# A change to a kernel

A Trainium2 kernel in raw Bass. Each change is traced through the code before it is run; then its result is given, and at the end why.

## The inputs

From the reference program:

~~~python
D_MODEL = 2048
BATCH = 1
SEQ = 256
DEPTH = 1
BLOCK = 128
N_BRANCH = 4
BRANCH_W = D_MODEL // 4
A_HEADS = 4
A_HD = BRANCH_W // (2 * A_HEADS)
B_WIDTH = BRANCH_W
B_BLOCKS = 8
B_CONV = 4
B_C = 8.0
C_HEADS = 4
C_HD = BRANCH_W // C_HEADS
D_HEADS = 8
D_KV = 2
D_GROUP = D_HEADS // D_KV
D_HD = BRANCH_W // D_HEADS
WINDOW = 128
D_FF = -(-8 * D_MODEL // (3 * 256)) * 256
IN_SIZES = (
    2 * A_HEADS * A_HD, 2 * A_HEADS * A_HD, 2 * A_HEADS * A_HD,
    B_WIDTH, B_WIDTH,
    C_HEADS * C_HD, C_HEADS * C_HD, C_HEADS * C_HD, C_HEADS,
    D_HEADS * D_HD, D_KV * D_HD, D_KV * D_HD,
    N_BRANCH * D_MODEL,
)
IN_COLS = sum(IN_SIZES)
RMS_EPS = 1e-6
NEG_INF = -1e30
BLK = 128
EPS = 1e-6
NEG = -1e30
TINY = 1e-30
FORCE = 1e4
A_DILATIONS = (1, 4, 16)
A_WINDOWS = (128, 512, 2048)
A_GROUPS = 3
A_HD_2 = 128
B_HEADS = 16
B_KV = 2
B_REP = B_HEADS // B_KV
B_HD = 64
CMP_LEN = 32
CMP_STRIDE = 16
CMP_HIDDEN = 128
SLC_LEN = 64
N_SEL = 16
WIN = 512
N_BRANCH_2 = 2
def setup_inputs(seed=0):
    out = dict(first_inputs(seed))
    for name, value in second_inputs(seed + 1).items():
        if name != "x":
            out[name + "_2"] = value
    return out
def setup_inputs(seed=0):
    import zlib
    import numpy as np
    out = dict(_drawn_inputs(seed))
    spreads = {}
    factors = {'b_gate': 5.916,
     'diff_lk1': 2.735,
     'diff_lq2': 2.823,
     'diff_subln': 3.683,
     'lru_ba': 8.0,
     'lru_bx': 8.0,
     'swa_sinks': 8.0,
     'norm_ffn': 2.813,
     'norm_mix_2': 6.435,
     'pe_cmp_k_2': 8.0,
     'norm_x_2': 8.0,
     'norm_mem_2': 8.0,
     'norm_ffn_2': 34.68,
     'norm_final_2': 32.313}
    for name, (base, spread) in spreads.items():
        noise = np.random.default_rng([zlib.crc32(name.encode()), seed]).standard_normal(out[name].shape)
        drawn = base * np.exp(spread * noise) if base else spread * noise
        out[name] = jnp.asarray(drawn.astype(out[name].dtype))
    for name, factor in factors.items():
        out[name] = (out[name] * factor).astype(out[name].dtype)
    return out
~~~

## The kernel

This version passes the check below. Parts that the changes do not touch are left out, as marked.

~~~python
from contextlib import ExitStack, contextmanager
from collections import defaultdict
import math
import numpy as np
import concourse.bass as bass
from concourse import mybir
F32 = mybir.dt.float32
BF16 = mybir.dt.bfloat16
F32R = mybir.dt.float32r
I32 = mybir.dt.int32
U32 = mybir.dt.uint32
ALU = mybir.AluOpType
ACT = mybir.ActivationFunctionType
AX = mybir.AxisListType
P = 128
D = 2048
T = 256
KC = D // P
# ... lines 19 to 24 left out
HW = D // 2
BRANCHES = 4
# ... lines 27 to 43 left out
A_Q, A_K, A_V, B_X, B_G, C_Q, C_K, C_V, D_Q, D_K, D_V, GATES = 0, 4, 8, 12, 16, 20, 24, 28, 32, 36, 37, 38
Q2, K2, V2, BQ2, BKV2, GATES2 = 0, 12, 24, 36, 44, 50
def weight_stream():
    full = D
    s = []
    def rows(name, tensor, at, n):
        s.append((name + "_a", 1, [(tensor, at + k, 0, full) for k in range(2)]))
        if n > 4:
# ... lines 52 to 62 stand in the diff
    s.append(("dil", 1, [("w_in_2", b + 4 * g + h, 0, full) for h in range(4) for g in range(3) for b in (V2, Q2, K2)]))
    s.append(("nsa_kv", 1, [("w_in_2", BKV2 + k, 0, full) for k in (0, 1, 3, 2, 5, 4)]))
    s.append(("nsa", 1, [("w_in_2", BQ2 + pair, 0, full) for pair in range(8)]))
# ... lines 66 to 72 left out
    for half in range(2):
# ... lines 74 to 77 left out
class Counts:
    def __init__(self, engine, sems, found):
        self.engine, self.sems, self.found = engine, sems, found
# ... lines 81 to 83 left out
    def at(self, key, more=0):
        v = self.n[key] + more
        per = self.per.get(key, 0)
        return v if self.turn is None or not per else self.turn * per + v
    def up(self, key):
        self.n[key] += 1
        self.last = key
        return self.sems[key], 1
    def next(self, key, unit=1):
        self.n["got " + key] += 1
        v = self.at("got " + key)
        return self.sems[key], v * unit
    def own(self):
        return self.sems[self.last], self.at(self.last)
    @contextmanager
    def loop(self, name, eng, turns):
# ... lines 100 to 168 left out
def build(nc, dram, out):
# ... lines 170 to 173 left out
    with ctx:
        S = {}
        def sem(*keys):
            for key in keys:
                S[key] = ctx.enter_context(nc.semaphore(key))
# ... lines 179 to 185 stand in the diff
        sem("scored", "exped", "normed", "gate_ready", "gate_free", "conv_ready", "small_hi", "small_lo")
        sem("lru_exp", "lru_m", "lru_s", "lsm_a", "lsm_b", "lsm_c", "cum_ready")
        sem("a_ms", "a_sd", "a_y", "cmp_in", "cmp_hid", "cmp_s", "kv_ready")
        sem("top_m", "top_e", "idx_ready", "lr_ready", "er_ready", "oh_ready", "g_stored", "w1_free", "lam_a", "lam_b", "masks_free", "out_ready", "y_ready", "xkh_ready", "xkl_ready", "kv2_ready")
# ... lines 190 to 196 left out
        ps = ctx.enter_context(nc.psum_tensor("ps", [P, 8, 512], F32))
# ... lines 198 to 201 left out
        xh, xl = x2[:, :, 0, :], x2[:, :, 1, :]
        raw = sb("raw", [P, RING, D])
        wh = sb("wh", [P, 4, HW], F32R)
        wl = sb("wl", [P, 4, HW], F32R)
# ... lines 206 to 216 left out
        small = sb("small", [P, 64])
# ... lines 218 to 222 left out
        def at(name, kb, shape, dt=F32):
            size = int(np.prod(shape[1:])) * (2 if dt == BF16 else 4)
            assert kb * 1024 + size <= arena_bytes, (name, kb, size, arena_bytes)
            return nc.alloc_sbuf_tensor_at(name, shape, dt, offset=arena0 + int(kb * 1024))
        y2 = at("y2", 0, [P, 16, 2, T], F32R)
        yh, yl = y2[:, :, 0, :], y2[:, :, 1, :]
# ... lines 229 to 235 left out
        tt = at("tt", 56, [P, 4, T])
# ... lines 237 to 239 left out
        qs = at("qs", 48, [P, 3, T])
        ks = at("ks", 51, [P, 3, T])
        vs = at("vs", 54, [P, 6, 2, P])
        nd2 = at("nd2", 60, [P, 3, 2, T])
        triu = at("triu", 66, [P, 2, T])
# ... lines 245 to 247 left out
        vt = at("vt", 80, [P, T])
        cumq = at("cumq", 70.25, [P, 32])
# ... lines 250 to 254 left out
        small_h = at("small_h", 76, [P, KC * 48], F32R)
        small_l = at("small_l", 79, [P, KC * 48], F32R)
        w1v = [at(f"w1v{q}", (12, 28, 50, 56)[q], [P, 8, P]) for q in range(4)]
        narrow = at("narrow", 69, [P, T])
# ... lines 259 to 263 left out
        w2 = at("w2", 74, [P, 2, P])
        hid_c = at("hid_c", 66.25, [P, 2, 16])
        sc = at("sc", 67, [P, 2, 2, 16])
# ... lines 267 to 272 stand in the diff
        hidT = at("hidT", 0, [P, FT, T])
        gt2 = at("gt2", 48, [P, 2, T])
        memT = at("memT", 0, [P, KC, T])
# ... lines 276 to 303 left out
        def p_col(name, j=0, n=1):
            o, w = PARAMS[name]
            return par[:, o + j:o + j + n]
        def p_dyn(name, j):
            o, w = PARAMS[name]
            return par[:, bass.ds(j + o, 1)]
        def one(ap3):
# ... lines 311 to 316 stand in the diff
            bank = (b + 2) % 4
            eng.wait_ge(S[f"full_{'va'[half]}{2 + bank}"], i * 2 + (route_base[half][bank] + (b + 2) // 4))
        block = ctx.enter_context(nc.Block())
        @block.sync
        def _(sp):
# ... lines 322 to 329 left out
            def send(chunk, turn, ordinal, slot):
                tensor, first, step, width = chunk
# ... lines 332 to 337 left out
                sp.dma_start(raw[:, slot, 0:width], src).then_inc(S[f"land{slot}"], 16)
# ... lines 339 to 353 left out
        def _(pe):
            k = Counts("PE", S, found)
            mm = nc.tensor.matmul
            fresh = []
            def reserve(*banks):
                for b in banks:
                    for e in "av":
                        key = f"full_{e}{b}"
                        if k.held.get(key, 0) != k.n[key]:
                            hold(pe, S[f"free_{e}{b}"], k.at(key))
                            k.held[key] = k.n[key]
# ... lines 365 to 373 left out
            def begin(ins, first):
                if first:
                    ins.then_inc(*k.up("begun"))
            def quarter(kc):
                if fresh and kc % 4 == 0:
# ... lines 379 to 385 stand in the diff
                        quarter(kc)
                        c = slice(kc % 8 * P, (kc % 8 + 1) * P)
                        begin(mm(o, wh[:, j, c], xh[:, kc, :], start=kc == 0, stop=False), kc % 8 == 0)
# ... lines 389 to 393 left out
                m.then_inc(*k.up(f"full_{reader}{b}"))
                fresh.clear()
            def turn_V(taken, b):
                reserve(taken, b)
                for i in range(2):
                    m = nc.tensor.transpose(ps[:, b, i * P:(i + 1) * P], vt[:, i * P:(i + 1) * P], ident[:])
# ... lines 400 to 417 stand in the diff
                for t0 in range(0, KC, 8):
                    j = high()
# ... lines 420 to 433 left out
            def residual(name, n):
# ... lines 435 to 443 left out
            def sum_squares():
                reserve(0)
                for q in range(4):
                    pe.wait_ge(*k.next("sq_ready"))
                    for kc in range(4 * q, 4 * q + 4):
                        m = mm(ps[:, 0, 0:T], ones[:], tmp[:, kc, :], start=kc == 0, stop=kc == KC - 1)
# ... lines 450 to 464 stand in the diff
                                            ident[0:width, 0:width])
                m.then_inc(*k.up(f"full_{reader}{b}"))
            def staged(*banks):
                reserve(*banks)
            def qk(b, q, key, lo=0, hi=P, more=None):
                reserve(b)
                for i in range(2):
                    o = ps[:, b, i * T:(i + 1) * T]
                    m = mm(o, q[lo:hi, i * P:(i + 1) * P], key[lo:hi, :], start=True, stop=more is None)
                    if more is not None:
                        m = more(o)
                m.then_inc(*k.up(f"full_v{b}"))
# ... lines 477 to 484 left out
            def pv_T(o, v, m, first, last):
                mm(o, v(0), pt[:, m, 0:T], start=first, stop=False, skip_group_check=True)
                return mm(o[:, P:T], v(1), pt[:, m, T:T + P], start=False, stop=last, skip_group_check=True)
# ... lines 488 to 490 left out
            for ct in range(4):
# ... lines 492 to 495 left out
                    pe.wait_ge(S["gates_in"], 16)
                for gate in range(2):
# ... lines 498 to 589 stand in the diff
            marks["ffn"] = k.n["full_v4"], k.n["full_v5"]
            with k.loop("ffn", pe, FT // 2):
# ... lines 592 to 599 left out
            def dil_finish(hh):
# ... lines 601 to 606 left out
                m.then_inc(*k.up("full_v6"))
            for h in range(4):
                for g in range(3):
# ... lines 610 to 617 left out
                    qk(2 + g, qs[:, g], ks[:, g])
            dil_finish(1)
            for j in range(6):
# ... lines 621 to 627 stand in the diff
                if kv == 0:
                    pe.wait_ge(S["small_in"], 32)
# ... lines 630 to 646 left out
                m.then_inc(*k.up("full_v7"))
            def nsa_finish(g):
# ... lines 649 to 664 left out
                m.then_inc(*k.up("full_v6"))
            pe.wait_ge(*k.next("kv2_ready"))
            for pair in range(8):
# ... lines 668 to 676 left out
                for hh in range(2):
# ... lines 678 to 680 left out
                    m.then_inc(*k.up(f"full_v{6 + hh}"))
# ... lines 682 to 684 left out
            pe.wait_ge(S["y_ready"], k.n["got y_ready"])
            marks["mix2"] = k.n["full_v5"]
            with k.loop("mix2", pe, KC // 4):
# ... lines 688 to 694 stand in the diff
            for h in range(4):
                tile_T(0)
# ... lines 697 to 700 left out
            def cross_finish(h):
# ... lines 702 to 708 left out
                mm(o[:, 0:P], vx[:, h, 1, :], pt[:, 0, T + P:2 * T], start=False, stop=True,
                   skip_group_check=True).then_inc(*k.up("full_v6"))
# ... lines 711 to 770 left out
        def _(act):
            k = Counts("ACT", S, found)
            f = nc.scalar.activation
            def own():
                act.wait_ge(*k.own())
            def take(b):
                act.wait_ge(S[f"full_a{b}"], k.at(f"free_a{b}", 1))
            def flag(key):
                own()
                f(small[:, 60:61], ones[:, 0:1], ACT.Copy).then_inc(*k.up(key))
            def half(free=False, width=HW):
                u = k.n["hi"]
                ring = u // 2 % RING
                if u % 2 == 0:
                    act.wait_ge(*k.next(f"land{ring}", 16))
                if not free and u >= 4:
                    hold(act, S["begun"], k.at("hi", -2))
                c = u % 2 * HW
                f(wh[:, u % 4, 0:width], raw[:, ring, c:c + width], ACT.Copy).then_inc(*k.up("hi"))
# ... lines 790 to 798 stand in the diff
                act.wait_ge(S[f"full_v{b}"], count)
                half(True)
            def xsplit(src, n, begun):
                x = k.n["xkh_ready"] % 2
                hold(act, S["begun"], begun)
                f(xkh[:, x, :], dyn(src, n), ACT.Copy).then_inc(*k.up("xkh_ready"))
            def residual(src, name, n, more=True):
# ... lines 806 to 833 left out
            def evac(b, dst, scale=None):
                take(b)
                src = ps[:, b, 0:T]
                if scale is None:
                    f(dst, src, ACT.Copy).then_inc(*k.up(f"free_a{b}"))
                else:
                    f(dst, src, ACT.Copy, scale=scale).then_inc(*k.up(f"free_a{b}"))
            def flat(t):
                return t.rearrange("p a b -> p (a b)")
            def exps(maps, joint=False):
                for m in maps:
                    for i in range(2):
                        bias = nmax[:, i:i + 1] if joint else nmax[:, 2 * m + i:2 * m + i + 1]
                        ins = f(pr[:, m, i, :], pr[:, m, i, :], ACT.Exp, bias=bias,
                                accum_out=ssum[:, 2 * m + i:2 * m + i + 1])
                        last = m == maps[-1] and i == 1
                        ins.then_inc(*k.up("exped" if last else "act"))
            def probs_out(maps, n_blocks=3):
                for m in maps:
                    take(2 + m)
                    w = n_blocks * P
                    f(pt[:, m, 0:w], ps[:, 2 + m, 0:w], ACT.Copy).then_inc(*k.up(f"free_a{2 + m}"))
# ... lines 856 to 860 left out
            f(small[:, 4:8], p_col("lambda", 0, 4), ACT.Abs).then_inc(*k.up("act"))
            own()
            f(small[:, 4:8], small[:, 4:8], ACT.Exp, scale=-1.0).then_inc(*k.up("lam_a"))
            act.wait_ge(*k.next("lam_b"))
            f(small[:, 4:8], small[:, 4:8], ACT.Ln).then_inc(*k.up("lam_a"))
            act.wait_ge(*k.next("lam_b"))
            f(small[:, 50:52], small[:, 48:50], ACT.Exp).then_inc(*k.up("lam_a"))
            for ct in range(4):
# ... lines 869 to 871 left out
                for b, dst, bias in ((2, rr, "ba"), (3, ii, "bx")):
                    take(b)
                    f(dst[:, ct, :], ps[:, b, 0:T], ACT.Sigmoid, bias=p_col(bias, ct)).then_inc(*k.up(f"free_a{b}"))
            act.wait_ge(*k.next("lam_b"))
            own()
            for ct in range(4):
                f(aa[:, ct, :], rr[:, ct, :], ACT.Exp, scale=small[:, ct:ct + 1]).then_inc(*k.up("act"))
            for ct in range(4):
                f(tt[:, ct, :], rr[:, ct, :], ACT.Tanh, scale=small[:, 8 + ct:9 + ct])\
# ... lines 881 to 927 stand in the diff
                for h in range(2):
                    last = f(ks[64 * h:64 * h + 64, 1 + g, :], ps[64 * g:64 * g + 64, 0, 0:T], ACT.Copy)
# ... lines 930 to 958 stand in the diff
                for n in range(2):
                    done(n)
                    f(gt2[:, n, :], ps[:, n, 0:T], ACT.Silu).then_inc(*k.up(f"free_a{n}"))
# ... lines 962 to 967 left out
            for h in range(4):
# ... lines 969 to 979 left out
                act.wait_ge(*k.next("scored"))
                exps([0, 1, 2], joint=True)
            probs_out([0, 1, 2])
            def spread(b, dst):
                for g in range(2):
                    for h in range(2):
                        last = f(dst[64 * h:64 * h + 64, g, :], ps[64 * g:64 * g + 64, b, 0:T], ACT.Copy)
                        last.then_inc(*k.up(f"free_a{b}" if g + h == 2 else "act"))
# ... lines 988 to 1093 left out
        def _(dve):
            k = Counts("DVE", S, found)
            v = nc.vector
            def own():
                dve.wait_ge(*k.own())
            def take(b):
                dve.wait_ge(S[f"full_v{b}"], k.at(f"free_v{b}", 1))
            def flag(key):
                own()
                v.memset(small[:, 63:64], 0.0).then_inc(*k.up(key))
            def step(ins):
                ins.then_inc(*k.up("dve"))
                own()
            def half(width=HW):
                u = k.n["lo"]
                ring = u // 2 % RING
                if u % 2 == 0:
                    dve.wait_ge(*k.next(f"land{ring}", 16))
                dve.wait_ge(S["hi"], k.at("lo", 1))
                c = u % 2 * HW
                v.tensor_tensor(wl[:, u % 4, 0:width], raw[:, ring, c:c + width], wh[:, u % 4, 0:width].bitcast(F32),
                                ALU.subtract).then_inc(*k.up("lo"))
            def split(width=HW):
                half()
                half(width)
# ... lines 1119 to 1123 left out
            def residual(src, name, n, more=True):
# ... lines 1125 to 1183 left out
            def take_y(b, n, lo=0):
                take(b)
                src = ps[:, b, 0:T]
                step(v.tensor_copy(dyn(yh, n), src))
                v.tensor_tensor(dyn(yl, n), src, dyn(yh, n).bitcast(F32), ALU.subtract).then_inc(*k.up(f"free_v{b}"))
                flag("y_ready")
# ... lines 1190 to 1212 left out
            for ct in range(4):
# ... lines 1214 to 1223 left out
                v.scalar_tensor_tensor(xc[:, ct, :], x3[0], p_col("conv_w", ct), xc[:, ct, :],
                                       ALU.mult, ALU.add).then_inc(*k.up("conv_ready"))
# ... lines 1226 to 1231 left out
            v.scalar_tensor_tensor(rr[:], rr[:], 1.0, tt[:], ALU.add, ALU.mult).then_inc(*k.up("lru_m"))
            dve.wait_ge(*k.next("lru_s"))
            step(v.tensor_tensor(ii[:], ii[:], rr[:], ALU.mult))
            for ct in range(4):
                v.tensor_tensor_scan(xc[:, ct, :], aa[:, ct, :], ii[:, ct, :], 0.0, ALU.mult,
                                     ALU.add).then_inc(*k.up("dve"))
            own()
            step(v.tensor_tensor(tt[:], gg[:], xc[:], ALU.mult))
            step(v.tensor_copy(yh[:, 4:8, :], tt[:]))
# ... lines 1241 to 1246 stand in the diff
                own()
                for i in range(2):
                    step(v.tensor_tensor_reduce(mscr[:], ysb[:, i, :], ysb[:, i, :], 1.0, 0.0, ALU.mult,
                                                ALU.add, small[:, 54 + i:55 + i]))
                v.tensor_scalar(small[:, 54:56], small[:, 54:56], 1.0 / P, EPS, ALU.mult,
                                ALU.add).then_inc(*k.up("a_ms"))
                dve.wait_ge(*k.next("a_sd"))
                step(v.reciprocal(small[:, 56:58], small[:, 54:56]))
# ... lines 1255 to 1323 stand in the diff
                own()
                for m in range(2):
# ... lines 1326 to 1337 stand in the diff
                for n in range(n_gates):
                    o = dyn(mixT, j) if n == 0 else mtmp[:]
                    take(banks[n])
                    v.tensor_tensor(o, ps[:, banks[n], 0:T], gt[:, 4 * (jj % 2) + n, :],
                                    ALU.mult).then_inc(*k.up(f"free_v{banks[n]}"))
# ... lines 1343 to 1354 stand in the diff
                for n in range(2):
                    split()
                    split()
                    dve.wait_ge(*k.next("gate_ready"))
                    take(4 + n)
                    v.tensor_tensor(dyn(hidT, i * 2 + n), ps[:, 4 + n, 0:T], gt2[:, n, :],
                                    ALU.mult).then_inc(*k.up(f"free_v{4 + n}"))
# ... lines 1362 to 1631 left out
        def _(pool):
# ... lines 1633 to 1678 left out
            for half in range(2):
                with k.loop(f"route{half}", pool, 4) as i:
                    for b in range(8):
# ... lines 1682 to 1684 left out
                        for part in range(2):
                            g.tensor_tensor(oh_g[:, b % 2, part], row, gate_parts[:, part, tok].unsqueeze(2)
                                            .to_broadcast([P, 8, HALF]), ALU.mult).then_inc(*k.up("lr_ready"))
# ... lines 1688 to 1694 left out
def layout(x):
    x = {k: np.asarray(v) for k, v in x.items()}
    w_in, w_in2 = x["w_in"][0], x["w_in_2"][0]
    cf, bg = 4096, 6400
    arrays = {
        "x": _feature_major(x["x"][0]),
# ... lines 1701 to 1707 stand in the diff
        "w_ffn_down": x["w_ffn_down"][0].reshape(FT, P, D),
        "w_in_2": _tiles(np.concatenate([w_in2[:, :bg], w_in2[:, bg + 48:]], axis=1)),
# ... lines 1710 to 1739 left out
    parts = {
# ... lines 1741 to 1765 left out
~~~

## The check

Each version is built for the chip and then run in the instruction-level simulator with its race detector on. The run must end, and the outputs must be finite and agree with the reference within bounds. A version can fail by a data race, a semaphore race, a deadlock, NaN or inf, wrong values, a read of memory that it has not written, or a refusal by the build. The simulator fills memory that was never written with NaN and refuses most reads of bytes that still belong to an earlier tile.

## Change 1, to the kernel above

~~~diff
--- before.py
+++ after.py
@@ -52,11 +52,15 @@
             s.append((name, n // 4 - 1, [(tensor, at + 2 + k, 4, full) for k in range(4)]))
         s.append((name + "_z", 1, [(tensor, at + n - 2 + k, 0, full) for k in range(2)]))
     s.append(("lru", 1, [("w_in", B_X + ct + 4 * g, 0, full) for ct in range(4) for g in range(2)]))
-    s.append(("diff", 1, [("w_in", b + h, 0, full) for h in range(4) for b in (A_V, A_Q, A_K)]))
-    s.append(("fox", 1, [("w_in", b + h, 0, full) for h in range(4) for b in (C_V, C_Q, C_K)]))
-    s.append(("swa", 1, [("w_in", b, 0, full) for b in (D_K, D_V, D_Q, D_Q + 1, D_Q + 2, D_Q + 3)]))
-    s.append(("mix", KC // 4, [x for jj in range(4) for x in
-              [("w_in", GATES + KC * n + jj, 4, full) for n in range(4)] + [("w_branch", jj, 4, full)]]))
+    def fill(n, q):
+        return [("w_in", GATES + KC * n + 4 * q + t, 0, full) for t in range(4)] + [("w_branch", 4 * n + q, 0, full)]
+    s.append(("diff", 1, [x for h in range(4) for x in
+              [("w_in", b + h, 0, full) for b in (A_V, A_Q, A_K)] + fill(1, h)]))
+    s.append(("fox", 1, [x for h in range(4) for x in
+              [("w_in", b + h, 0, full) for b in (C_V, C_Q, C_K)] + fill(0, h)]))
+    s.append(("swa", 1, [("w_in", b, 0, full) for b in (D_K, D_V)] +
+              [x for p in range(4) for x in [("w_in", D_Q + p, 0, full)] + fill(2, p)]))
+    s.append(("mix", 1, [x for q in range(4) for x in fill(3, q)]))
     rows("out", "w_out", 0, KC)
     s.append(("ffn", FT // 2, [(w, k, 2, full) for k in range(2) for w in ("w_ffn_gate", "w_ffn_up")]))
     rows("down", "w_ffn_down", 0, FT)
@@ -179,7 +183,7 @@
         sem("params_in", "x_in0", "x_in1", "x_in2", "x_in3", "mem_in", "gates_in", "small_in", "keys_in", "mem_normed", "wk_in", "wv_in", "out_done", "table_ready")
         sem(*[f"land{s}" for s in range(RING)])
         sem("hi", "lo", "begun")
-        for b in range(8):
+        for b in range(12):
             sem(*[f"{what}_{e}{b}" for what in ("full", "free") for e in "av"])
         sem("act", "dve", "pool")
         sem("xh_ready", "xl_ready", "sq_ready", "tmp_ready", "h_ready", "src_ready", "rs_var", "rs_std")
@@ -267,6 +271,11 @@
         pc = at("pc", 56, [P, 2, 2, P])
         ptc = at("ptc", 58, [P, 2, T])
         bg2 = at("bg2", 75, [P, 2, 48])
+        mix1 = at("mix1", 16, [P, KC, T])
+        gt1 = at("gt1", 72, [P, 8, T])
+        mtmp1 = at("mtmp1", 58, [P, T])
+        f_h = at("f_h", 81, [P, 4 * KC], F32R)
+        f_l = at("f_l", 81.25, [P, 4 * KC], F32R)
         mixT = at("mixT", 32, [P, KC, T])
         gt = at("gt", 48, [P, 8, T])
         mtmp = at("mtmp", 56, [P, T])
@@ -311,6 +320,10 @@
             return ap3.rearrange("p o t -> p (o t)")
         def dyn(t, j):
             return t[:, j, :] if isinstance(j, int) else one(t[:, bass.ds(j, 1), :])
+        def reg(b):
+            bank, side = {8: (5, 1), 9: (4, 1), 10: (6, 1), 11: (7, 1)}.get(b, (b, 0))
+            return ps[:, bank, side * T:(side + 1) * T]
+        Y_AT = {1: 0, 0: 4, 2: 0, 3: 4}
         route_base = []
         marks = {}
         def routed(eng, half, i, b):
@@ -379,7 +392,7 @@
                     pe.wait_ge(*fresh[kc // 4])
             def tile_T(b, reader="a"):
                 reserve(b)
-                o = ps[:, b, 0:T]
+                o = reg(b)
                 for kc0 in range(0, KC, 8):
                     j = high()
                     for kc in range(kc0, kc0 + 8):
@@ -400,18 +413,25 @@
                 m.then_inc(*k.up(f"full_a{b}"))
             def parts_T(parts):
                 kc = 0
-                for b, nk in parts:
+                for b, y0, nk in parts:
                     reserve(b)
-                    o = ps[:, b, 0:T]
+                    o = reg(b)
                     for n in range(nk):
                         if kc % 8 == 0:
                             j = unit()
                         c = slice(kc % 8 * P, (kc % 8 + 1) * P)
-                        begin(mm(o, wh[:, j, c], yh[:, kc, :], start=n == 0, stop=False), kc % 8 == 0)
-                        mm(o, wh[:, j, c], yl[:, kc, :], start=False, stop=False)
-                        m = mm(o, wl[:, j, c], yh[:, kc, :], start=False, stop=n == nk - 1)
+                        begin(mm(o, wh[:, j, c], yh[:, y0 + n, :], start=n == 0, stop=False), kc % 8 == 0)
+                        mm(o, wh[:, j, c], yl[:, y0 + n, :], start=False, stop=False)
+                        m = mm(o, wl[:, j, c], yh[:, y0 + n, :], start=False, stop=n == nk - 1)
                         kc += 1
                     m.then_inc(*k.up(f"full_v{b}"))
+            def fill_gate(j):
+                tile_T(8 if j % 2 else 5)
+            def fill_mix(n, q):
+                if q == 0:
+                    pe.wait_ge(S["y_ready"], {1: 4, 0: 8, 2: 12, 3: 16}[n])
+                parts_T([(b, Y_AT[n], 4) for b in (9, 10, 11, 9)])
+                marks["wb", n, q] = k.n["full_v9"]
             def rows(first, last):
                 x = k.n["got xkl_ready"] % 2
                 pe.wait_ge(*k.next("xkl_ready"))
@@ -450,15 +470,16 @@
                 m.then_inc(*k.up("full_v0"))
             def normed_x():
                 fresh.extend([k.next("xl_ready") for q in range(4)])
-            def small_tile(b, width, reader):
+            def small_mm(b, width, wh_s, wl_s):
                 reserve(b)
                 pe.wait_ge(*k.next("small_lo"))
                 for kc in range(KC):
                     c, o = slice(kc * width, (kc + 1) * width), ps[0:width, b, 0:T]
-                    mm(o, small_h[:, c], xh[:, kc, :], start=kc == 0, stop=False)
-                    mm(o, small_h[:, c], xl[:, kc, :], start=False, stop=False)
-                    m = mm(o, small_l[:, c], xh[:, kc, :], start=False, stop=kc == KC - 1)
+                    mm(o, wh_s[:, c], xh[:, kc, :], start=kc == 0, stop=False)
+                    mm(o, wh_s[:, c], xl[:, kc, :], start=False, stop=False)
+                    m = mm(o, wl_s[:, c], xh[:, kc, :], start=False, stop=kc == KC - 1)
                 m.then_inc(*k.up(f"full_a{b}"))
+            def small_turn(b, width, reader):
                 reserve(b)
                 for tq in range(2):
                     m = nc.tensor.transpose(ps[:, b, tq * 64:tq * 64 + width], narrow[0:width, tq * P:(tq + 1) * P],
@@ -498,92 +519,96 @@
                     reserve(2 + gate)
                     mm(ps[:, 2 + gate, 0:T], wab[:, gate, ct, :], xc[:, ct, :], start=True,
                        stop=True).then_inc(*k.up(f"full_a{2 + gate}"))
-            def diff_finish(hh):
+            for h in range(4):
+                tile_T(0)
+                tile_T(1)
+                turn_V(0, 4)
+                tile_T(0)
+                fill_gate(4 * h)
+                staged(0, 1)
+                for m in range(2):
+                    qk(2 + m, qs[:, 0], ks[:, 0], 64 * m, 64 * m + 64)
+                fill_gate(4 * h + 1)
+                fill_gate(4 * h + 2)
                 pe.wait_ge(*k.next("normed"))
                 turn_probs([0])
-                staged(2)
+                fill_gate(4 * h + 3)
+                staged(2, 4)
                 reserve(6)
-                v = vs[:, hh]
+                v = vs[:, h % 2]
                 mm(ps[:, 6, 0:P], pt[:, 0, 0:P], v[:, 0, :], start=True, stop=True)
                 mm(ps[:, 6, P:T], pt[:, 0, P:T], v[:, 0, :], start=True, stop=False)
                 mm(ps[:, 6, P:T], pt[:, 0, T:T + P], v[:, 1, :], start=False,
                    stop=True).then_inc(*k.up("full_v6"))
+                fill_mix(1, h)
                 pe.wait_ge(*k.next("a_y"))
                 reserve(7)
                 for i in range(2):
                     m = nc.tensor.transpose(ps[:, 7, i * P:(i + 1) * P], ysb[:, i, :], ident[:])
                 m.then_inc(*k.up("full_v7"))
+            def less_cum(o):
+                for st in range(2):
+                    m = mm(o, cumq[:, 16 + st:17 + st].to_broadcast([P, P]), triu[:, st, :],
+                           start=False, stop=st == 1)
+                return m
             for h in range(4):
-                tile_T(h % 2)
-                tile_T((h + 1) % 2)
-                turn_V(h % 2, 4)
-                tile_T(h % 2)
-                if h:
-                    diff_finish((h - 1) % 2)
+                tile_T(0)
+                if h == 0:
+                    small_mm(7, 4, f_h, f_l)
+                tile_T(1)
+                turn_V(0, 4)
+                if h == 0:
+                    small_turn(7, 4, "v")
+                tile_T(0)
+                if h == 0:
+                    pe.wait_ge(*k.next("lsm_c"))
+                    reserve(7)
+                    for i in range(2):
+                        for st in range(2):
+                            m = mm(ps[:, 7, 4 * i:4 * i + 4], triu[:, st, i * P:(i + 1) * P],
+                                   cumq[:, 8 + 4 * st:12 + 4 * st], start=st == 0, stop=st == 1)
+                    m.then_inc(*k.up("full_v7"))
+                fill_gate(4 * h)
                 staged(0, 1)
-                for m in range(2):
-                    qk(2 + m, qs[:, 0], ks[:, 0], 64 * m, 64 * m + 64)
-            diff_finish(1)
-            small_tile(7, 4, "v")
-            pe.wait_ge(*k.next("lsm_c"))
-            reserve(7)
-            for i in range(2):
-                for st in range(2):
-                    m = mm(ps[:, 7, 4 * i:4 * i + 4], triu[:, st, i * P:(i + 1) * P],
-                           cumq[:, 8 + 4 * st:12 + 4 * st], start=st == 0, stop=st == 1)
-            m.then_inc(*k.up("full_v7"))
-            def fox_finish(hh):
+                pe.wait_ge(*k.next("cum_ready"))
+                qk(2, qs[:, 0], ks[:, 0], more=less_cum)
+                fill_gate(4 * h + 1)
+                fill_gate(4 * h + 2)
                 pe.wait_ge(*k.next("normed"))
                 turn_probs([0])
-                staged(2)
+                fill_gate(4 * h + 3)
+                staged(2, 4)
                 reserve(6)
-                pv_T(ps[:, 6, 0:T], lambda kt: vs[:, hh, kt, :], 0, True, True).then_inc(*k.up("full_v6"))
-            for h in range(4):
-                tile_T(h % 2)
-                tile_T((h + 1) % 2)
-                turn_V(h % 2, 4)
-                tile_T(h % 2)
-                if h:
-                    fox_finish((h - 1) % 2)
-                staged(0, 1)
-                pe.wait_ge(*k.next("cum_ready"))
-                def less_cum(o):
-                    for st in range(2):
-                        m = mm(o, cumq[:, 16 + st:17 + st].to_broadcast([P, P]), triu[:, st, :],
-                               start=False, stop=st == 1)
-                    return m
-                qk(2, qs[:, 0], ks[:, 0], more=less_cum)
-            fox_finish(1)
+                pv_T(ps[:, 6, 0:T], lambda kt: vs[:, h % 2, kt, :], 0, True, True).then_inc(*k.up("full_v6"))
+                fill_mix(0, h)
             tile_T(0)
             tile_T(1)
-            def swa_finish(g):
+            for pair in range(4):
+                tile_T(0)
+                if pair == 0:
+                    turn_V(1, 4)
+                fill_gate(4 * pair)
+                staged(0, 1)
+                for hh in range(2):
+                    qk(2 + hh, qs[:, 0], ks[:, 1 + pair // 2], 64 * hh, 64 * hh + 64)
+                fill_gate(4 * pair + 1)
+                fill_gate(4 * pair + 2)
                 pe.wait_ge(*k.next("normed"))
                 turn_probs([0, 1])
-                staged(2, 3)
+                fill_gate(4 * pair + 3)
+                staged(2, 3, 4)
                 reserve(6)
+                g = pair // 2
                 for hh in range(2):
                     m = pv_T(ps[64 * hh:64 * hh + 64, 6, 0:T], lambda kt: vs[:, 0, kt, 64 * g:64 * g + 64],
                              hh, True, True)
                 m.then_inc(*k.up("full_v6"))
-            for pair in range(4):
-                tile_T(pair % 2)
-                if pair == 0:
-                    turn_V(1, 4)
-                if pair:
-                    swa_finish((pair - 1) // 2)
-                staged(0, 1)
-                for hh in range(2):
-                    qk(2 + hh, qs[:, 0], ks[:, 1 + pair // 2], 64 * hh, 64 * hh + 64)
-            swa_finish(1)
-            for _ in range(16):
-                k.n["got y_ready"] += 1
-            pe.wait_ge(S["y_ready"], k.n["got y_ready"])
-            marks["mix"] = k.n["full_v7"]
-            with k.loop("mix", pe, KC // 4):
-                for jj in range(4):
-                    for n in range(4):
-                        tile_T(n)
-                    parts_T([(4 + n, 4) for n in range(4)])
+                fill_mix(2, pair)
+            for q in range(4):
+                for t in range(4):
+                    fill_gate(4 * q + t)
+                fill_mix(3, q)
+            k.n["got y_ready"] = 16
             residual("out", KC)
             sum_squares()
             normed_x()
@@ -621,7 +646,8 @@
                 tile_T(j % 2)
                 if j in (3, 5):
                     turn_V(0, 5)
-            small_tile(7, 48, "a")
+            small_mm(7, 48, small_h, small_l)
+            small_turn(7, 48, "a")
             for kv in range(2):
                 pe.wait_ge(*k.next("cmp_in"))
                 pe.wait_ge(*((S["wk_in"], 16) if kv == 0 else (S["wv_in"], 64)))
@@ -688,7 +714,7 @@
                 for jj in range(4):
                     for n in range(2):
                         tile_T(n)
-                    parts_T([(4, 4), (5, 8)])
+                    parts_T([(4, 0, 4), (5, 4, 8)])
             residual("out2", KC)
             sum_squares()
             normed_x()
@@ -790,9 +816,23 @@
             def split(free=False, width=HW):
                 half()
                 half(free, width)
-            def done(b):
+            def done(b, meanwhile=None):
                 half()
+                if meanwhile is not None:
+                    meanwhile()
                 take(b)
+                half(True)
+            def gate(n, j, meanwhile=None):
+                b = 8 if j % 2 else 5
+                done(b, meanwhile)
+                f(gt1[:, j % 8, :], reg(b), ACT.Sigmoid, bias=p_col("b_gate", KC * n + j)).then_inc(*k.up(f"free_a{b}"))
+                if j % 4 == 3:
+                    flag("gate_ready")
+            def mixed_in(n, q, meanwhile=None):
+                half()
+                if meanwhile is not None:
+                    meanwhile()
+                act.wait_ge(S["full_v9"], marks["wb", n, q])
                 half(True)
             def done_v(b, count):
                 half()
@@ -881,47 +921,52 @@
                     .then_inc(*k.up("lru_exp" if ct == 3 else "act"))
             act.wait_ge(*k.next("lru_m"))
             f(rr[:], rr[:], ACT.Sqrt).then_inc(*k.up("lru_s"))
-            def diff_out():
-                probs_out([0])
+            def diff_scale():
                 act.wait_ge(*k.next("a_ms"))
                 f(small[:, 54:56], small[:, 54:56], ACT.Sqrt).then_inc(*k.up("a_sd"))
+            def exps_of(maps):
+                act.wait_ge(*k.next("scored"))
+                exps(maps)
             for h in range(4):
-                done(h % 2)
-                evac(h % 2, vt[:])
-                done((h + 1) % 2)
-                evac((h + 1) % 2, qs[:, 0], 64.0 ** -0.5)
+                done(0)
+                evac(0, vt[:])
+                done(1)
+                evac(1, qs[:, 0], 64.0 ** -0.5)
                 if h == 0:
                     act.wait_ge(S["y_ready"], 1)
                 evac(4, flat(vs[:, h % 2]))
-                done(h % 2)
-                evac(h % 2, ks[:, 0])
-                if h:
-                    diff_out()
-                act.wait_ge(*k.next("scored"))
-                exps([0, 1])
-            diff_out()
-            f(small_h[:, 0:4 * KC], p_col("w_cf", 0, 4 * KC), ACT.Copy).then_inc(*k.up("small_hi"))
-            take(7)
-            f(narrow[0:4, :], ps[0:4, 7, 0:T], ACT.Copy).then_inc(*k.up("free_a7"))
-            act.wait_ge(*k.next("lsm_a"))
-            f(small[:, 24:32], small[:, 16:24], ACT.Abs).then_inc(*k.up("act"))
-            own()
-            f(small[:, 24:32], small[:, 24:32], ACT.Exp, scale=-1.0).then_inc(*k.up("lsm_b"))
-            act.wait_ge(*k.next("lsm_a"))
-            f(small[:, 24:32], small[:, 24:32], ACT.Ln).then_inc(*k.up("lsm_b"))
+                done(0)
+                evac(0, ks[:, 0])
+                gate(1, 4 * h)
+                gate(1, 4 * h + 1, lambda: exps_of([0, 1]))
+                gate(1, 4 * h + 2)
+                gate(1, 4 * h + 3, lambda: probs_out([0]))
+                mixed_in(1, h, diff_scale)
             for h in range(4):
-                done(h % 2)
-                evac(h % 2, vt[:])
-                done((h + 1) % 2)
-                evac((h + 1) % 2, qs[:, 0], 128.0 ** -0.5)
+                if h == 0:
+                    f(f_h[:], p_col("w_cf", 0, 4 * KC), ACT.Copy).then_inc(*k.up("small_hi"))
+                done(0)
+                evac(0, vt[:])
+                if h == 0:
+                    take(7)
+                    f(narrow[0:4, :], ps[0:4, 7, 0:T], ACT.Copy).then_inc(*k.up("free_a7"))
+                done(1)
+                evac(1, qs[:, 0], 128.0 ** -0.5)
                 evac(4, flat(vs[:, h % 2]))
-                done(h % 2)
-                evac(h % 2, ks[:, 0])
-                if h:
-                    probs_out([0])
-                act.wait_ge(*k.next("scored"))
-                exps([0])
-            probs_out([0])
+                if h == 0:
+                    act.wait_ge(*k.next("lsm_a"))
+                    f(small[:, 24:32], small[:, 16:24], ACT.Abs).then_inc(*k.up("act"))
+                    own()
+                    f(small[:, 24:32], small[:, 24:32], ACT.Exp, scale=-1.0).then_inc(*k.up("lsm_b"))
+                    act.wait_ge(*k.next("lsm_a"))
+                    f(small[:, 24:32], small[:, 24:32], ACT.Ln).then_inc(*k.up("lsm_b"))
+                done(0)
+                evac(0, ks[:, 0])
+                gate(0, 4 * h)
+                gate(0, 4 * h + 1, lambda: exps_of([0]))
+                gate(0, 4 * h + 2)
+                gate(0, 4 * h + 3, lambda: probs_out([0]))
+                mixed_in(0, h)
             done(0)
             own()
             for g in range(2):
@@ -930,29 +975,28 @@
                     last.then_inc(*k.up("free_a0" if g + h == 2 else "act"))
             done(1)
             evac(1, vt[:])
-            for pair in range(4):
-                done(pair % 2)
-                evac(pair % 2, qs[:, 0], 64.0 ** -0.5)
-                if pair == 0:
-                    evac(4, flat(vs[:, 0]))
-                if pair:
-                    probs_out([0, 1])
+            def exps_sinks(pair):
                 act.wait_ge(*k.next("scored"))
                 for m in range(2):
                     for i in range(2):
                         f(small[:, 40 + 2 * m + i:41 + 2 * m + i], p_col("sinks", 2 * pair + m), ACT.Exp,
                           bias=nmax[:, 2 * m + i:2 * m + i + 1]).then_inc(*k.up("act"))
                 exps([0, 1])
-            probs_out([0, 1])
-            with k.loop("mix", act, KC // 4) as i:
-                for jj in range(4):
-                    for n in range(4):
-                        done(n)
-                        f(gt[:, 4 * (jj % 2) + n, :], ps[:, n, 0:T], ACT.Sigmoid,
-                          bias=p_dyn("b_gate", i * 4 + (KC * n + jj))).then_inc(*k.up(f"free_a{n}"))
-                    flag("gate_ready")
-                    done_v(7, i * 4 + (marks["mix"] + jj + 1))
-            residual(mixT, "out", KC)
+            for pair in range(4):
+                done(0)
+                evac(0, qs[:, 0], 64.0 ** -0.5)
+                if pair == 0:
+                    evac(4, flat(vs[:, 0]))
+                gate(2, 4 * pair)
+                gate(2, 4 * pair + 1, lambda: exps_sinks(pair))
+                gate(2, 4 * pair + 2)
+                gate(2, 4 * pair + 3, lambda: probs_out([0, 1]))
+                mixed_in(2, pair)
+            for q in range(4):
+                for t in range(4):
+                    gate(3, 4 * q + t)
+                mixed_in(3, q)
+            residual(mix1, "out", KC)
             norm(hT)
             split(True)
             with k.loop("ffn", act, FT // 2) as i:
@@ -1241,6 +1285,26 @@
             step(v.tensor_tensor(yl[:, 4:8, :], tt[:], yh[:, 4:8, :].bitcast(F32), ALU.subtract))
             for ct in range(4):
                 flag("y_ready")
+            def chunk(meanwhile=None):
+                half()
+                if meanwhile is not None:
+                    meanwhile()
+                half()
+            def mix_in(n, q, meanwhile=None):
+                if meanwhile is not None:
+                    meanwhile()
+                half()
+                dve.wait_ge(*k.next("gate_ready"))
+                for t, b in enumerate((9, 10, 11, 9)):
+                    j = 4 * q + t
+                    o = mix1[:, j, :] if n == 1 else mtmp1[:]
+                    take(b)
+                    v.tensor_tensor(o, reg(b), gt1[:, j % 8, :], ALU.mult).then_inc(*k.up(f"free_v{b}"))
+                    own()
+                    if n != 1:
+                        step(v.tensor_tensor(mix1[:, j, :], mix1[:, j, :], mtmp1[:], ALU.add))
+                    if t == 2:
+                        half()
             def diff_end(h):
                 take(6)
                 v.tensor_copy(ysb[:], ps[:, 6, 0:T].rearrange("p (i e) -> p i e", i=2)).then_inc(*k.up("free_v6"))
@@ -1255,69 +1319,80 @@
                 for i in range(2):
                     v.scalar_tensor_tensor(ysb[:, i, :], ysb[:, i, :], small[:, 56 + i:57 + i], gln[:],
                                            ALU.mult, ALU.mult).then_inc(*k.up("dve" if i == 0 else "a_y"))
-                take_y(7, h)
-            for h in range(4):
-                split()
-                split()
-                split()
-                if h:
-                    diff_end(h - 1)
+            def diff_scores(h):
                 for m in range(2):
                     score(m, nd_causal[:], slope(SLOPE_A + h))
                 bring_max(2)
+            def diff_probs():
                 dve.wait_ge(*k.next("exped"))
                 step(v.reciprocal(rinv[:, 0:4], ssum[:, 0:4]))
                 step(v.tensor_scalar(rinv[:, 2:4], rinv[:, 2:4], small[:, 52:53], None, ALU.mult))
                 normalise(2, "dve")
                 own()
                 v.tensor_tensor(pr[:, 0], pr[:, 0], pr[:, 1], ALU.add).then_inc(*k.up("normed"))
-            diff_end(3)
-            dve.wait_ge(*k.next("small_hi"))
-            v.tensor_tensor(small_l[:, 0:4 * KC], p_col("w_cf", 0, 4 * KC), small_h[:, 0:4 * KC].bitcast(F32),
-                            ALU.subtract).then_inc(*k.up("small_lo"))
-            take(7)
-            v.tensor_tensor(small[:, 16:24].rearrange("p (i h) -> p i h", i=2),
-                            ps[:, 7, 0:P].rearrange("p (i c) -> p i c", i=2)[:, :, 0:4],
-                            p_col("fox_b_f", 0, 4).unsqueeze(1).to_broadcast([P, 2, 4]),
-                            ALU.add).then_inc(*k.up("free_v7"))
-            flag("lsm_a")
-            dve.wait_ge(*k.next("lsm_b"))
-            step(v.tensor_scalar(small[:, 24:32], small[:, 24:32], 1.0, None, ALU.add))
-            flag("lsm_a")
-            dve.wait_ge(*k.next("lsm_b"))
-            step(v.tensor_scalar(small[:, 16:24], small[:, 16:24], 0.0, None, ALU.min))
-            v.tensor_tensor(cumq[:, 8:16], small[:, 16:24], small[:, 24:32], ALU.subtract)\
-                .then_inc(*k.up("lsm_c"))
-            take(7)
-            v.tensor_copy(cumq[:, 0:8], ps[:, 7, 0:8]).then_inc(*k.up("free_v7"))
-            own()
             for h in range(4):
-                lf = cumq[:, 8:16].rearrange("p (s h) -> p h s", s=2)[:, bass.ds(h, 1), :]
-                v.tensor_scalar(cumq[:, 16:18], lf.rearrange("p o s -> p (o s)"), -1.0, None, ALU.mult)\
-                    .then_inc(*k.up("cum_ready"))
-                split()
-                split()
-                split()
+                chunk()
                 if h:
-                    take_y(6, h + 7)
+                    take_y(7, Y_AT[0] + h - 1)
+                chunk()
+                chunk()
+                chunk(lambda: diff_scores(h))
+                chunk(diff_probs)
+                chunk()
+                chunk()
+                mix_in(1, h, lambda: diff_end(h))
+            def fox_scores(h):
                 take(2)
                 for i in range(2):
                     cq = cumq[:, bass.ds(h + 4 * i, 1)]
                     v.scalar_tensor_tensor(pr[:, 0, i, :], ps[:, 2, i * T:(i + 1) * T], cq, nd2[:, 1, i, :],
                                            ALU.add, ALU.add).then_inc(*k.up("free_v2" if i else "dve"))
                 bring_max(1)
+            def fox_probs():
                 dve.wait_ge(*k.next("exped"))
                 step(v.reciprocal(rinv[:, 0:2], ssum[:, 0:2]))
                 normalise(1)
                 own()
-            take_y(6, 11)
+            for h in range(4):
+                if h == 0:
+                    dve.wait_ge(*k.next("small_hi"))
+                    v.tensor_tensor(f_l[:], p_col("w_cf", 0, 4 * KC), f_h[:].bitcast(F32),
+                                    ALU.subtract).then_inc(*k.up("small_lo"))
+                    take_y(7, Y_AT[0] + 3)
+                chunk()
+                chunk()
+                if h == 0:
+                    take(7)
+                    v.tensor_tensor(small[:, 16:24].rearrange("p (i h) -> p i h", i=2),
+                                    ps[:, 7, 0:P].rearrange("p (i c) -> p i c", i=2)[:, :, 0:4],
+                                    p_col("fox_b_f", 0, 4).unsqueeze(1).to_broadcast([P, 2, 4]),
+                                    ALU.add).then_inc(*k.up("free_v7"))
+                    flag("lsm_a")
+                    dve.wait_ge(*k.next("lsm_b"))
+                    step(v.tensor_scalar(small[:, 24:32], small[:, 24:32], 1.0, None, ALU.add))
+                    flag("lsm_a")
+                    dve.wait_ge(*k.next("lsm_b"))
+                    step(v.tensor_scalar(small[:, 16:24], small[:, 16:24], 0.0, None, ALU.min))
+                    v.tensor_tensor(cumq[:, 8:16], small[:, 16:24], small[:, 24:32], ALU.subtract)\
+                        .then_inc(*k.up("lsm_c"))
+                    own()
+                lf = cumq[:, 8:16].rearrange("p (s h) -> p h s", s=2)[:, bass.ds(h, 1), :]
+                v.tensor_scalar(cumq[:, 16:18], lf.rearrange("p o s -> p (o s)"), -1.0, None, ALU.mult)\
+                    .then_inc(*k.up("cum_ready"))
+                chunk()
+                if h == 0:
+                    take(7)
+                    v.tensor_copy(cumq[:, 0:8], ps[:, 7, 0:8]).then_inc(*k.up("free_v7"))
+                    own()
+                chunk(lambda: fox_scores(h))
+                chunk(fox_probs)
+                chunk()
+                chunk()
+                mix_in(0, h, lambda: take_y(6, Y_AT[2] + h))
             step(v.tensor_scalar(small[:, 12:20], p_col("sinks", 0, 8), -1.0, None, ALU.mult))
-            split()
-            split()
-            for pair in range(4):
-                split()
-                if pair:
-                    take_y(6, 12 + pair - 1)
+            chunk()
+            chunk()
+            def swa_scores(pair):
                 for m in range(2):
                     score(m, nd2[:, 0], slope(SLOPE_D + 2 * pair + m))
                 bring_max(2, "dve")
@@ -1326,12 +1401,23 @@
                     c = slice(2 * m, 2 * m + 2)
                     v.tensor_scalar(nmax[:, c], nmax[:, c], small[:, 12 + 2 * pair + m:13 + 2 * pair + m], None,
                                     ALU.min).then_inc(*k.up("scored" if m else "dve"))
+            def swa_probs():
                 dve.wait_ge(*k.next("exped"))
                 step(v.tensor_tensor(rinv[:, 0:4], ssum[:, 0:4], small[:, 40:44], ALU.add))
                 step(v.reciprocal(rinv[:, 0:4], rinv[:, 0:4]))
                 normalise(2)
                 own()
-            take_y(6, 15)
+            for pair in range(4):
+                chunk()
+                chunk(lambda: swa_scores(pair))
+                chunk(swa_probs)
+                chunk()
+                chunk()
+                mix_in(2, pair, lambda: take_y(6, Y_AT[3] + pair))
+            for q in range(4):
+                for t in range(4):
+                    chunk()
+                mix_in(3, q)
             flag("masks_free")
             def mixed(j, jj, n_gates, banks):
                 dve.wait_ge(*k.next("gate_ready"))
@@ -1343,12 +1429,7 @@
                     own()
                     if n:
                         step(v.tensor_tensor(dyn(mixT, j), dyn(mixT, j), mtmp[:], ALU.add))
-            with k.loop("mix", dve, KC // 4) as i:
-                for jj in range(4):
-                    for n in range(5):
-                        split()
-                    mixed(i * 4 + jj, jj, 4, (4, 5, 6, 7))
-            residual(mixT, "out", KC)
+            residual(mix1, "out", KC)
             norm(hT, "norm_ffn")
             split()
             with k.loop("ffn", dve, FT // 2) as i:
@@ -1701,7 +1782,7 @@
         "mem": _feature_major(x["mem_2"][0]),
         "w_in": _tiles(np.concatenate([w_in[:, :cf], w_in[:, cf + 4:]], axis=1)),
         "w_branch": np.ascontiguousarray(
-            x["w_branch"][0].reshape(BRANCHES, 4, P, KC, P).transpose(3, 2, 0, 1, 4)).reshape(KC, P, D),
+            x["w_branch"][0].reshape(BRANCHES, 4, P, 4, 4, P).transpose(0, 3, 2, 4, 1, 5)).reshape(KC, P, D),
         "w_out": x["w_out"][0].reshape(KC, P, D),
         "w_ffn_gate": _tiles(x["w_ffn_gate"][0]),
         "w_ffn_up": _tiles(x["w_ffn_up"][0]),
~~~

### Trace

1. Hunks in order.
- Weight stream: per head, V/Q/K, then four gate tiles and one branch chunk (`fill`). "mix" becomes 4 × `fill(3, q)`.
- Semaphores: `full_/free_` keys for 12 regions.
- SBUF: `mix1` 16–32 KB, `gt1` 72–80, `mtmp1` 58–59, `f_h` 81, `f_l` 81.25.
- `reg`: 8→bank 5 upper half, 9→bank 4 upper, 10→6 upper, 11→7 upper. `Y_AT = {1: 0, 0: 4, 2: 0, 3: 4}`.
- PE: `tile_T` and `parts_T` through `reg`; `fill_gate`, `fill_mix`; small tile split in two; the diff, fox, swa and mix loops rewritten.
- PE second layer: `small_mm` + `small_turn`, and `(5, 4, 8)`.
- ACT: `done` with `meanwhile`, `gate`, `mixed_in`, new loops.
- DVE: `chunk`, `mix_in`, new loops, `take_y` slots changed.
- Layout: `w_branch` reordered to (branch, quarter).

2. Is the stream consumed in order? Diff h=0: stream V, Q, K, g0..g3, wb. PE: `tile_T(0)`, `tile_T(1)`, `tile_T(0)`, `fill_gate(0..3)`, `fill_mix(1, 0)`: 8 chunks, 16 halves. ACT: 3 `done`, 4 `gate`, 1 `mixed_in`, two halves each, also 16. DVE: 7 `chunk` plus two halves in `mix_in` (before t=0 and after t=2), also 16. Swa: 2 + 4·6 = 26 chunks on all three. The last mix quarter is 5 each. Counts agree.

3. Does the branch layout match? `reshape(4, 4, P, 4, 4, P)` has axes (n, k, row, q, t, col), and `transpose(0, 3, 2, 4, 1, 5)` gives (n, q, row, t, k, col). Row 4n+q is then [P, 2048] with t outer and k inner. `parts_T([(b, Y_AT[n], 4) for b in (9, 10, 11, 9)])` takes four k blocks per output t. Correct.

4. Can the interleaving deadlock at the scores? Number g0=0,1, g1=2,3, g2=4,5. ACT `gate(1, 4h+1)` makes u=6, needing begun of the first four, then waits `scored`. DVE has done g1.a after ACT's earlier `half()`; `diff_scores` takes banks 2 and 3, filled by PE after g0. Then `exped` returns, and DVE's g1.b came before `diff_probs`, so PE finishes g1 and ACT's `take(8)` passes. `normed` comes from `diff_probs`, and g3.b follows once ACT has passed `take(8)`. `probs_out` runs in gate 3 after `turn_probs`, which PE issues before `fill_gate(3)`. No cycle. Fox takes the same path; its `lsm_c` chain has ACT waiting `lsm_a` after `evac(4)` and DVE after two chunks, while PE has issued `small_turn` before K. That closes too.

5. `mixed_in` waits `full_v9` at `marks["wb", n, q]`; region 9 is raised twice per fill, so the marks are 2, 4, ..., 32. In `parts_T` the second use of 9 reserves `free_v9`, which DVE raises at t=0 before waiting for 10. Good. `k.n["got y_ready"] = 16` equals 4 lru + 4 diff + 4 fox + 4 swa.

6. Do half-bank regions collide? ACT reads region 5 after `half(True)`, while PE may start region 8 in the same bank, since `reserve(8)` waits only for the `free_*8` keys. The columns are disjoint, 0:256 against 256:512. `start` clears bits of the bank, but the previous group has stopped, so sums survive. The Trainium skill's PSUM page says disjoint columns of one bank still collide on the chip. If the detector works by bank, this is a B; if by bytes, nothing overlaps. The same sharing runs through 4/9, 6/10 and 7/11, so it is pervasive and open.

7. `mix1` overlaps y2 slots 8–15 (y2 is 2 KB per slot, 32 KB in all). `Y_AT` uses only slots 0–7, bytes 0–16 KB, and the first mix1 write (n=1) is a plain write. The later `residual(mix1, ...)` reads 16–32 KB. No overlap with live slots. `gt1` holds 8 tiles, indexed `j % 8`. Gate 4(q+2) would overwrite quarter q. ACT reaches it only after `mixed_in` of quarter q+1, whose `full_v9` needs `free_v9` from DVE's t=0 of that quarter, after DVE finished q. Closed.

8. Who writes each branch's y before `fill_mix` reads it?
- Branch 0, diff: `take_y(7, Y_AT[0] + h - 1)` and `+ 3`, slots 4–7. Read at 4–7.
- Branch 2, fox: `take_y(6, Y_AT[2] + h)`, slots 0–3. Read at 0–3.
- Branch 3, swa: slots 4–7. Read at 4–7.
- Branch 1, lru: the unchanged lines are `step(v.tensor_copy(yh[:, 4:8, :], tt[:]))` and `yl[:, 4:8, :]`. These write slots 4–7, but `fill_mix(1, h)` reads `yh[:, y0 + n, :]` with y0 = `Y_AT[1]` = 0, slots 0–3.

Does another line put lru at 0? The before version had lru at 4–7 with diff at 0–3 (`take_y(7, h)`), so the lru lines were right for that map and were not moved. The wait in `fill_mix` is `y_ready` ≥ 4, met by the four flags after the lru write; it orders PE behind slots 4–7 and says nothing about 0–3. No printed DVE line writes slots 0–3 before fox h=0.

9. What happens: in diff h=0..3, PE multiplies branch 1's weights by bytes 0–8 KB of the arena. The true lru output in slots 4–7 is then overwritten by diff's `take_y`, and nothing ever multiplies it. `mix1` starts from this product for all 16 tiles, so the loss reaches every output.

10. Are bytes 0–8 KB finite then? Some of the arena's tensors stand in omitted lines. x2 (32 KB), wh and wl (16 KB each), an arena of at least 82 KB, the raw ring and the residual stream leave little of the roughly 208 KB for a separate 16 KB `tmp`. The first norm's squares therefore plausibly sit in the arena, giving stale data, which the simulator may refuse to read. If nothing wrote there, the read yields NaN or is refused.

11. Remaining places: `(4, 0, 4), (5, 4, 8)` reproduces the earlier running kc of 0–3 and 4–11. `small_mm` with `f_h`: ACT writes it before `small_hi`, DVE writes `f_l` before `small_lo`. Semaphores grow by 16; the printed list stays under the 256 on the core, of which some are reserved.

12. Weighing: the lru slot mismatch is certain on every schedule. The half-bank sharing is a possible B, dependent on how the detector sees banks. The wrong slots point to wrong values, with a refused or never-written read as the next possibility. The forecast is wrong values.

Verdict before the run: it gives wrong values (chance of passing: 4 in 100).

### Result

The version failed with a data race.

~~~text
PsumBankConflict: PSUM bank conflict (core 0): Activation READ(ps) and the earlier PE WRITE(ps) both use PSUM bank 5, partitions 0-31, and nothing orders them: the earlier instruction is PE instruction #617 and engine Activation is only synchronized with PE instructions through #602.
Prior Instruction I-2364 :  PE Matmult out=[dt.float32@ps_set+2816:[[4096, 128], [1, 256]]] in=[dt.float32r@x2_set+2560:[[8192, 128], [1, 256]], dt.float32r@wh_set+640:[[4096, 128], [1, 128]]] start_tensor_calc=False stop_tensor_calc=False tile_size=(128, 128) tile_position=(0, 0) 
Current Instruction I-18053 : ACT Activation out=[dt.float32@gt1_95_set:[[2048, 128], [1, 256]]] in=[dt.float32@ps_set+2560:[[4096, 128], [1, 256]], dt.float32@par_set+144:[[788, 128], [1, 1]], 1, 0] func=ActivationFunctionType.Sigmoid  update:S[free_a5]++1
~~~

## Trying a fix

Step 6's open case: PE #617 writes `ps_set+2816` (region 8) while Activation, synchronized through #602, reads `ps_set+2560` (region 5), both bank 5. Regions 9, 10, 11 need whole banks under existing keys too. Step 8's slot mismatch needs `Y_AT` to put lru at 4.

~~~diff
--- before.py
+++ after.py
@@ -184,5 +184,5 @@
         sem(*[f"land{s}" for s in range(RING)])
         sem("hi", "lo", "begun")
-        for b in range(12):
+        for b in range(8):
             sem(*[f"{what}_{e}{b}" for what in ("full", "free") for e in "av"])
         sem("act", "dve", "pool")
@@ -322,7 +322,6 @@
             return t[:, j, :] if isinstance(j, int) else one(t[:, bass.ds(j, 1), :])
         def reg(b):
-            bank, side = {8: (5, 1), 9: (4, 1), 10: (6, 1), 11: (7, 1)}.get(b, (b, 0))
-            return ps[:, bank, side * T:(side + 1) * T]
-        Y_AT = {1: 0, 0: 4, 2: 0, 3: 4}
+            return ps[:, b, 0:T]
+        Y_AT = {1: 4, 0: 0, 2: 4, 3: 0}
         route_base = []
         marks = {}
@@ -427,10 +426,10 @@
                     m.then_inc(*k.up(f"full_v{b}"))
             def fill_gate(j):
-                tile_T(8 if j % 2 else 5)
+                tile_T(1 if j % 2 else 5)
             def fill_mix(n, q):
                 if q == 0:
                     pe.wait_ge(S["y_ready"], {1: 4, 0: 8, 2: 12, 3: 16}[n])
-                parts_T([(b, Y_AT[n], 4) for b in (9, 10, 11, 9)])
-                marks["wb", n, q] = k.n["full_v9"]
+                parts_T([(b, Y_AT[n], 4) for b in (4, 6, 7, 4)])
+                marks["wb", n, q] = k.n["full_v4"]
             def rows(first, last):
                 x = k.n["got xkl_ready"] % 2
@@ -824,5 +823,5 @@
                 half(True)
             def gate(n, j, meanwhile=None):
-                b = 8 if j % 2 else 5
+                b = 1 if j % 2 else 5
                 done(b, meanwhile)
                 f(gt1[:, j % 8, :], reg(b), ACT.Sigmoid, bias=p_col("b_gate", KC * n + j)).then_inc(*k.up(f"free_a{b}"))
@@ -833,5 +832,5 @@
                 if meanwhile is not None:
                     meanwhile()
-                act.wait_ge(S["full_v9"], marks["wb", n, q])
+                act.wait_ge(S["full_v4"], marks["wb", n, q])
                 half(True)
             def done_v(b, count):
@@ -1296,5 +1295,5 @@
                 half()
                 dve.wait_ge(*k.next("gate_ready"))
-                for t, b in enumerate((9, 10, 11, 9)):
+                for t, b in enumerate((4, 6, 7, 4)):
                     j = 4 * q + t
                     o = mix1[:, j, :] if n == 1 else mtmp1[:]
~~~

Gates now use banks 5 and 1, mixes 4, 6, 7, 4. Each shared bank has one key pair per reader, and `reserve` waits for both readers, so every write follows the last read. DVE takes banks 6 and 7 in PE's order. With the new `Y_AT`, lru and diff keep their old slots. The added waits could close a cycle, though none shows in the printed order; arena overlaps in left-out lines remain the larger risk. Chance of passing: 70 in 100.

The patched version passed the check.

The run confirms that whole-bank regions under shared keys and the new `Y_AT` pass together; it tests neither alone, and the patched version was not run on a chip. The patch cures the fault. It adds waits: odd gates share bank 1 with the query tile of diff and fox and the value tile of swa, mix products wait for the readers of banks 4, 6 and 7, and the diff transpose into bank 7 waits for DVE's product.

## Why change 1 failed

The rule is the Trainium skill's PSUM page: different engines must not access one bank and 32-partition quadrant at the same time, even at disjoint columns. Before the change, each gate tile and each mix product had a bank to itself, so the keys `reserve` waits for covered the whole bank. The page measured a TensorE write against a ScalarE read as an error in which the reader mostly gets wrong data, so the fault is real on a chip when the two accesses overlap in time.

The trace in hindsight. Step 6 had the right pair and rule, then stopped: "If the detector works by bank, this is a B; if by bytes, nothing overlaps." It had already seen that `reserve(8)` waits only for the `free_*8` keys. The rule it cited settles that disjoint columns do not help on a chip, so the missing order was a fault whatever the detector does; the message shows that the check, too, works by bank.

Step 12 then ranked step 8 above it as certain on every schedule. The missing order is just as certain, and it is met at the first gates of diff, before any output is compared.

Step 4 followed the timing that makes the overlap possible: conversion runs two chunks ahead of the tile, so the weights of the next gate are ready before ACT reads the current one.

Step 8's lru mismatch is real in the printed code, but its effect was not run by itself. The patched version removes it by changing `Y_AT`, which puts branch 1 back at slot 4, where the unchanged lru lines write.

To carry over. When a change packs two separately guarded regions into one PSUM bank on the same 32-partition quadrants, check that each engine's access to one half is ordered against other engines' accesses to the other half, because disjoint columns do not separate them. Semaphores kept per region do not guard the bank.
